# A change to a kernel

A Trainium2 kernel in raw Bass. Each change is traced through the code before it is run; then its result is given, and at the end why.

## The inputs

From the reference program:

~~~python
D_MODEL = 1024
BATCH = 1
SEQ = 1024
DEPTH = 2
D_PLE = 256
N_MIXERS = 2
GDN_HEADS = 8
GDN_DK = 128
GDN_DV = 128
GDN_CONV = 4
GDN_CHUNK = 64
GDN_QK = GDN_HEADS * GDN_DK
GDN_V = GDN_HEADS * GDN_DV
GDN_IN = 2 * GDN_QK + 2 * GDN_V + 2 * GDN_HEADS
FOX_HEADS = 16
FOX_DH = 64
FOX_BLOCK = 128
FOX_W = FOX_HEADS * FOX_DH
FOX_IN = 4 * FOX_W + FOX_HEADS
N_GDN = (DEPTH + 1) // 2
N_FOX = DEPTH // 2
DN_ALPHA = (2 * DEPTH) ** 0.25
DN_BETA = (8 * DEPTH) ** -0.25
LN_EPS = 1e-5
RMS_EPS = 1e-6
kernel_name = 'hybrid_gdn_fox_deepnorm_ple'
F32 = jnp.float32
_drawn_inputs = setup_inputs
def setup_inputs(seed: int = 0) -> dict:
    key = jax.random.key(seed)
    ks = jax.random.split(key, 20)
    nrm = jax.random.normal
    x = nrm(ks[0], (BATCH, SEQ, D_MODEL), F32)
    p = nrm(ks[1], (DEPTH, BATCH, SEQ, D_PLE), F32)
    ln_g = 1.0 + 0.02 * nrm(ks[2], (DEPTH, D_MODEL), F32)
    ln_b = 0.02 * nrm(ks[3], (DEPTH, D_MODEL), F32)
    ple_w_gate = nrm(ks[4], (DEPTH, D_MODEL, D_MODEL), F32) * D_MODEL ** -0.5
    ple_w_proj = nrm(ks[5], (DEPTH, D_PLE, D_MODEL), F32) * D_PLE ** -0.5
    gdn_w_in = nrm(ks[6], (N_GDN, D_MODEL, GDN_IN), F32) * D_MODEL ** -0.5
    gdn_conv_w = nrm(ks[7], (N_GDN, GDN_CONV, 2 * GDN_QK + GDN_V), F32) * GDN_CONV ** -0.5
    gdn_a_log = jnp.log(jax.random.uniform(ks[8], (N_GDN, GDN_HEADS), F32, 1.0, 16.0))
    dt = jnp.exp(jax.random.uniform(ks[9], (N_GDN, GDN_HEADS), F32, np.log(1e-3), np.log(1e-1)))
    gdn_dt_bias = dt + jnp.log(-jnp.expm1(-dt))
    gdn_norm_g = 1.0 + 0.02 * nrm(ks[10], (N_GDN, GDN_DV), F32)
    gdn_w_out = nrm(ks[11], (N_GDN, GDN_V, D_MODEL), F32) * (GDN_V ** -0.5) * DN_BETA
    fox_w_in = nrm(ks[12], (N_FOX, D_MODEL, FOX_IN), F32) * D_MODEL ** -0.5
    fox_b_f = jax.random.uniform(ks[13], (N_FOX, FOX_HEADS), F32, 1.0, 5.0)
    fox_q_norm_g = 1.0 + 0.02 * nrm(ks[14], (N_FOX, FOX_DH), F32)
    fox_k_norm_g = 1.0 + 0.02 * nrm(ks[15], (N_FOX, FOX_DH), F32)
    fox_w_out = nrm(ks[16], (N_FOX, FOX_W, D_MODEL), F32) * (FOX_W ** -0.5) * DN_BETA
    return {'x': x, 'p': p, 'ln_g': ln_g, 'ln_b': ln_b, 'ple_w_gate': ple_w_gate,
            'ple_w_proj': ple_w_proj, 'gdn_w_in': gdn_w_in, 'gdn_conv_w': gdn_conv_w,
            'gdn_a_log': gdn_a_log, 'gdn_dt_bias': gdn_dt_bias, 'gdn_norm_g': gdn_norm_g,
            'gdn_w_out': gdn_w_out, 'fox_w_in': fox_w_in, 'fox_b_f': fox_b_f,
            'fox_q_norm_g': fox_q_norm_g, 'fox_k_norm_g': fox_k_norm_g, 'fox_w_out': fox_w_out}
def setup_inputs(seed=0):
    import zlib
    import numpy as np
    out = dict(_drawn_inputs(seed))
    spreads = {}
    factors = {'gdn_norm_g': 8.0, 'fox_q_norm_g': 8.0, 'fox_k_norm_g': 8.0}
    for name, (base, spread) in spreads.items():
        noise = np.random.default_rng([zlib.crc32(name.encode()), seed]).standard_normal(out[name].shape)
        drawn = base * np.exp(spread * noise) if base else spread * noise
        out[name] = __import__('jax').numpy.asarray(drawn.astype(out[name].dtype))
    for name, factor in factors.items():
        out[name] = (out[name] * factor).astype(out[name].dtype)
    return out
~~~

## The kernel

This version passes the check below. Parts that the changes do not touch are left out, as marked.

~~~python
import numpy as np
from contextlib import ExitStack
import concourse.bass as bass
from concourse import mybir
F32 = mybir.dt.float32
F32R = mybir.dt.float32r
ALU = mybir.AluOpType
ACT = mybir.ActivationFunctionType
P = 128
D = 1024
T = 1024
KT = D // P
NT = T // P
HALF = 512
H = 8
DK = 128
TAPS = 4
# ... lines 18 to 23 left out
class Phase(ExitStack):
# ... lines 25 to 27 left out
    def sb(self, name, shape, dtype=F32):
        return self.enter_context(self.nc.sbuf_tensor(f"{self.name}_{name}", shape, dtype))
    def ps(self, name, shape):
        return self.enter_context(self.nc.psum_tensor(f"{self.name}_{name}", shape, F32))
    def sem(self, name):
        self.semaphores.append(self.nc.alloc_semaphore(f"{self.name}_{name}"))
        return self.semaphores[-1]
# ... lines 35 to 47 left out
class Step:
    def __init__(self, engine, own):
        self.engine, self.own, self.value = engine, own, {}
    def __call__(self, instruction, signal=None, ends=True):
        if not ends:
            return
        sem = self.own if signal is None else signal
# ... lines 55 to 59 left out
        step(pool.affine_select(out=ap, in_=ap, compare_op=compare, fill=fill, base=base,
                                pattern=pattern, channel_multiplier=multiplier))
    step(pool.memset(c["ident"][:], 0.0))
    step(pool.affine_select(out=c["ident"][:], in_=c["ident"][:], compare_op=ALU.not_equal, fill=1.0, base=0,
                            pattern=[[-1, P]], channel_multiplier=1), ident_made)
    step(pool.memset(c["tri"][:], 1.0))
    step(pool.affine_select(out=c["tri"][:], in_=c["tri"][:], compare_op=ALU.is_ge, fill=0.0, base=0,
                            pattern=[[1, P]], channel_multiplier=-1), ident_made)
# ... lines 68 to 74 left out
    step(pool.affine_select(out=view, in_=view, compare_op=ALU.not_equal, fill=-1.0, base=-1,
                            pattern=[[-2, P // 2]], channel_multiplier=1))
# ... lines 77 to 85 left out
def warm_up(pe, c, bank, rounds=9):
# ... lines 87 to 143 left out
def delta_net(nc, past, c, ring, turned_input, after, xh, xl, gates, w_in, gate_bias, a_log_dram, conv_w, norm_g, g_rows_dram, weights, qkvz_space, o_t,
              w_out, residual):
    with Phase(nc, "gdn", past) as ph:
        sb, ps, sem = ph.sb, ph.ps, ph.sem
# ... lines 148 to 220 left out
        def columns(j):
# ... lines 222 to 333 left out
        def _(pe):
# ... lines 335 to 386 left out
            def part_work(s):
# ... lines 388 to 396 left out
                for n, k in steps:
                    t, cols = n // 2, slice(n % 2 * HALF, (n % 2 + 1) * HALF)
# ... lines 399 to 410 left out
            def column_sums(outs, src, signal):
# ... lines 412 to 414 left out
                mm.then_inc(signal, 1)
            def turn(out, src, signal, chunks):
                for n in chunks:
                    mm = pe.transpose(out[:, chunk(n)], src[:, chunk(n)], c["ident"][:])
                mm.then_inc(signal, 1)
# ... lines 420 to 530 left out
        def _(act):
# ... lines 532 to 537 left out
            def take_unit(it, u):
# ... lines 539 to 553 left out
                step(act.activation(qkvz[:, it % 2, kind, half * HALF:(half + 1) * HALF], unit[n % 2][:], ACT.Copy,
                                    scale=taps[:, TAPS - 1, kind * H + it:kind * H + it + 1]), unit_taken)
# ... lines 556 to 576 left out
            def root(out, sums, signal, scale, bias):
                nc.scalar.preload_act_table_set("natural_log_exp_and_others")
                for half, part in enumerate(sums):
                    step(act.activation(out[:, half * HALF:(half + 1) * HALF], part, ACT.Ln, bias=bias,
                                        scale=scale))
# ... lines 582 to 631 left out
            for it in range(H + 1):
                p = it - 1
                for s in range(STEPS):
# ... lines 635 to 647 left out
                    if s == AT_KEYS:
                        act.wait_ge(k_turned, p + 1)
                        for n in range(NT):
                            step(act.activation(k_rows[:, chunk(n)], w0[:, chunk(n)], ACT.Copy,
                                                scale=gates["k_decay"][:, n, p:p + 1]),
# ... lines 653 to 656 left out
                    if s == AT_VALUES:
                        act.wait_ge(v_turned, p + 1)
                        for n in range(NT):
                            step(act.activation(v_rows[:, chunk(n)], w1[:, chunk(n)], ACT.Copy,
                                                scale=gates["beta"][:, n, p:p + 1]),
# ... lines 662 to 687 left out
        def _(dve):
# ... lines 689 to 708 left out
            def gate_work(s):
# ... lines 710 to 724 left out
                if s == AT_G_SUMS:
# ... lines 726 to 730 left out
                    step(dve.scalar_tensor_tensor(gates["neg_beta_eg"][:], gates["neg_beta_eg"][:], -1.0,
                                                  gates["beta"][:], ALU.mult, ALU.mult))
            def convolve(it, u, part):
# ... lines 734 to 741 left out
                step(dve.scalar_tensor_tensor(out, shifted, weight, out, ALU.mult, ALU.add),
                     conv_made if part == TAPS - 1 else None)
            def own_work(h, s):
                if s == AT_DECAYS:
                    dve.wait_ge(masks_made, 1)
                    dve.wait_ge(g_loaded, 16 * (h + 1))
                    for n in range(NT):
                        step(dve.scalar_tensor_tensor(lower[:, chunk(n)], g_rows[:, chunk(n)],
                                                      gates["g"][:, n, h:h + 1], c["above_big"][:],
# ... lines 751 to 753 left out
                    for n in range(NT):
                        step(dve.scalar_tensor_tensor(att_t[:, chunk(n)], g_rows[:, chunk(n)],
                                                      gates["g"][:, n, h:h + 1], c["below_neg"][:],
                                                      ALU.subtract, ALU.min), exponents, n == NT - 1)
            def head_work(p, s):
                if s == AT_KK:
                    dve.wait_ge(kk_made, p + 1)
                    dve.wait_ge(decays, 2 * p + 1)
                    for g in range(2):
                        for n in range(4 * g, 4 * g + 4):
                            step(dve.scalar_tensor_tensor(lower[:, chunk(n)], w2[:, chunk(n)],
                                                          gates["beta"][:, n, p:p + 1], lower[:, chunk(n)],
                                                          ALU.mult, ALU.mult), None, n % 4 == 3)
                    for m in range(2):
                        for b in range(2):
# ... lines 769 to 772 left out
                            step(dve.tensor_tensor(to, source, below, ALU.mult))
                            step(dve.tensor_tensor(to, to, one, ALU.add), inv2_made if m and b else None)
                if s == AT_O_NORM:
                    dve.wait_ge(o_rms, p + 1)
                    dve.wait_ge(z_ready, p + 1)
                    step(dve.scalar_tensor_tensor(o_t[:, p], o_t[:, p], gain[:, 0:1], eg[:], ALU.mult, ALU.mult))
                    step(dve.tensor_tensor(o_t[:, p], o_t[:, p], qkvz[:, p % 2, 3], ALU.mult), o_done)
                if s == AT_QK:
                    dve.wait_ge(qk_made, p + 1)
                    dve.wait_ge(decays, 2 * p + 2)
                    step(dve.tensor_tensor(att_t[:, 0:HALF], w1[:, 0:HALF], att_t[:, 0:HALF], ALU.mult))
                    step(dve.tensor_tensor(att_t[:, HALF:T], w1[:, HALF:T], att_t[:, HALF:T], ALU.mult), att_made)
                level, what = (s - AT_LEVELS) // 2, (s - AT_LEVELS) % 2
                if 0 <= level < LEVELS:
                    last = level == LEVELS - 1
                    if what == 0:
                        dve.wait_ge(y_product, LEVELS * p + level + 1)
                        if last:
                            step(dve.tensor_scalar(y[:], w2[:, HALF:HALF + T // 4], -1.0, None, ALU.mult), y_made)
                        else:
                            mask = c["level_mask"][:, level].unsqueeze(1).to_broadcast([P, NT // 2, P // 4])
                            for b in range(2):
                                step(dve.tensor_tensor(y[:, b * P:(b + 1) * P].rearrange("p (n t) -> p n t", t=P // 4),
                                                       w2[:, b * HALF:b * HALF + P].rearrange("p (n t) -> p n t", t=P // 4),
                                                       mask, ALU.mult), y_made if b else None)
                    if what == 1:
                        dve.wait_ge(x_product, LEVELS * p + level + 1)
                        for m in range(2):
# ... lines 801 to 804 left out
                            else:
                                x = inv_t[:].rearrange("p (q m n two t) -> p q m n two t", q=NT // 2, m=2, two=2, t=2 << level)[:, :, m, :, 1]
                                new = w1[:, m * HALF:m * HALF + P].rearrange("p (q n t) -> p q n t", q=NT // 2, t=2 << level)
                                step(dve.tensor_tensor(x, x, new, ALU.add), x_made if m else None)
                n, what = (s - AT_CHUNKS) // 3, (s - AT_CHUNKS) % 3
                if 0 <= n < NT and s >= AT_CHUNKS:
                    if what == 0 and n:
                        dve.wait_ge(ks_made, (NT - 1) * p + n)
                        step(dve.scalar_tensor_tensor(rest[:], w2[:, 0:P], gates["neg_beta_eg"][:, n, p:p + 1],
                                                      v_rows[:, chunk(n)], ALU.mult, ALU.add), rest_made)
# ... lines 815 to 817 left out
                    if what == 2 and n < NT - 1:
# ... lines 819 to 821 left out
                        else:
                            new = dve.scalar_tensor_tensor(state[:, (n + 1) % 2], state[:, n % 2],
                                                           gates["last"][:, n, p:p + 1], w1[:, 0:P], ALU.mult, ALU.add)
                        step(new, s_made)
            def take_part(n):
                t, cols = n // 2, slice(n % 2 * HALF, (n % 2 + 1) * HALF)
                dve.wait_ge(part_made, n + 1)
                dve.wait_ge(old_loaded[t % 2], 16 * (t // 2 + 1))
                step(dve.scalar_tensor_tensor(qkvz_space[:, t, cols], old(t)[:, cols], ALPHA, unit[n % 2][:],
                                              ALU.mult, ALU.add), part_taken)
# ... lines 832 to 846 left out
def mixer_out(nc, past, c, ring, ahead, after, o, parts, residual, w_out, ln_g, ln_b, w_hi, w_lo, x1, final, weights, lead, more, name):
    with Phase(nc, name, past) as ph:
        sb, ps, sem = ph.sb, ph.ps, ph.sem
# ... lines 850 to 852 left out
        old = sb("old", [P, 2, D])
        mixed = sb("mixed", [P, 2, D])
        gain, shift = sb("gain", [P, D]), sb("shift", [P, D])
        stats, moments = sb("stats", [P, 2, 2, 6]), sb("moments", [P, 2, 2])
        rstd, eps = sb("rstd", [P, 2]), sb("eps", [P, 1])
        out = [ps(f"y{n}", [P, D]) for n in range(4)]
# ... lines 859 to 865 left out
        eps_made, half_made = sem("eps_made"), sem("half_made")
# ... lines 867 to 878 left out
        def _(sp):
# ... lines 880 to 884 left out
            if not parts:
                for n in range(RAW, 2 * KT):
                    k, cols = n // 2, slice(n % 2 * HALF, (n % 2 + 1) * HALF)
                    sp.wait_ge(w_low, n - RAW + 1)
                    sp.dma_start(w_raw[:, n % RAW], w_out[k * P:(k + 1) * P, cols]).then_inc(w_loaded[n % RAW], 16)
# ... lines 890 to 901 left out
        def _(pe):
            def multiply(i, k, halves=(0, 1)):
                if i >= 4:
                    pe.wait_ge(mixed_made, i - 3)
                y = out[i % 4]
                for half in halves:
                    if k not in own_ks(turns[i], half):
                        continue
                    first = k == own_ks(turns[i], half)[0]
                    cols = slice(half * HALF, (half + 1) * HALF)
                    pe.matmul(y[:, cols], o_hi[:, i % OB, k, :], w_hi[:, k, cols], start=first, stop=False)
                    pe.matmul(y[:, cols], o_hi[:, i % OB, k, :], w_lo[:, k, cols], start=False, stop=False)
                    mm = pe.matmul(y[:, cols], o_lo[:, i % OB, k, :], w_hi[:, k, cols], start=False,
                                   stop=(k == KT - 1))
                if k == KT - 1:
                    mm.then_inc(y_made if half else half_made, 1)
            warm_up(pe, c, out[3], 4 if parts else 9)
            if not parts:
                pe.wait_ge(o_low, pieces_before(1))
                for k in range(KT):
                    pe.wait_ge(w_low, 2 * k + 2)
                    multiply(0, k)
                    if k == 0:
                        pe.wait_ge(o_low, pieces_before(2))
                    multiply(1, k)
            for i in range(0 if parts else 2, NT):
                pe.wait_ge(o_low, pieces_before(i + 1))
                if i == NT - 1:
                    for half in range(2):
                        for k in range(KT):
                            multiply(i, k, (half,))
                    break
                for k in range(KT):
                    multiply(i, k)
            pe.wait_ge(mixed_made, 5)
            warm_up(pe, c, out[0], 7 if parts else 6)
        def halves(i):
            t = turns[i]
            for n, ks in enumerate(pieces(i)):
                yield pieces_before(i) + n, ks, o[:, ks, t * P:(t + 1) * P]
        @block.scalar
        def _(act):
            step = Step(act, act_step)
            def o_part(t):
                if t >= OB:
                    act.wait_ge(y_made, t - OB + 1)
                for n, ks, src in halves(t):
# ... lines 949 to 952 left out
            for k in range(KT):
# ... lines 954 to 959 left out
                for n in (2 * k, 2 * k + 1):
                    if n >= RAW:
                        act.wait_ge(w_loaded[n % RAW], 16 * (n // RAW))
                    cols = slice(n % 2 * HALF, (n % 2 + 1) * HALF)
                    step(act.activation(w_hi[:, k, cols], w_raw[:, n % RAW], ACT.Copy), w_high)
# ... lines 965 to 969 left out
            for t in range(NT - 1):
# ... lines 971 to 975 left out
                step(act.activation(r, r, ACT.Exp, scale=-0.5), rstd_made)
# ... lines 977 to 979 left out
        def _(dve):
            step = Step(dve, dve_step)
            step(dve.memset(eps[:], LN_EPS), eps_made)
            def o_part(t):
                for n, ks, src in halves(t):
# ... lines 985 to 987 left out
            for k in range(KT):
# ... lines 989 to 992 left out
                for n in (2 * k, 2 * k + 1):
                    cols = slice(n % 2 * HALF, (n % 2 + 1) * HALF)
                    dve.wait_ge(w_high, n + 1)
                    step(dve.tensor_tensor(w_lo[:, k, cols], w_raw[:, n % RAW], w_hi[:, k, cols].bitcast(F32),
                                           ALU.subtract), w_low)
            o_part(2)
            for i, t in enumerate(turns):
# ... lines 1000 to 1006 left out
                for half in range(2):
                    cols = slice(half * HALF, (half + 1) * HALF)
                    if half == 0 and i == NT - 1:
                        dve.wait_ge(half_made, 1)
                    else:
                        dve.wait_ge(y_made, i + 1)
                    row = (x1[:, t] if i == NT - 1 else mixed[:, b])[:, cols]
                    if 2 * t + half < parts:
                        mix = dve.tensor_tensor(row, x1[:, t, cols], out[i % 4][:, cols], ALU.add)
                    else:
                        mix = dve.scalar_tensor_tensor(row, old[:, whole.index(t) % 2, cols], ALPHA,
                                                       out[i % 4][:, cols], ALU.mult, ALU.add)
# ... lines 1019 to 1025 left out
                if i == NT - 2:
                    step(dve.scalar_tensor_tensor(mixed[:, b], mixed[:, b], moments[:, b, 0:1], gain[:], ALU.subtract, ALU.mult))
                    step(dve.scalar_tensor_tensor(x1[:, t], mixed[:, b], rstd[:, b:b + 1], shift[:], ALU.mult, ALU.add))
                    continue
                step(dve.tensor_scalar(mixed[:, b], mixed[:, b], moments[:, b, 0:1], rstd[:, b:b + 1],
                                       ALU.subtract, ALU.mult))
                if i == 0:
                    dve.wait_ge(ln_loaded, 32)
                step(dve.tensor_tensor(mixed[:, b], mixed[:, b], gain[:], ALU.mult), scaled)
        @block.gpsimd
        def _(pool):
# ... lines 1037 to 1040 left out
            if parts:
                lead_row()
            pool.wait_ge(ln_loaded, 32)
            for i in range(NT - 2):
                pool.wait_ge(scaled, i + 1)
# ... lines 1046 to 1051 stand in the diff
        sb, ps, sem = ph.sb, ph.ps, ph.sem
        KW = KP + KT
        FIRST, LOADED = 2, 4
        w_hi, w_lo = sb("w_hi", [P, KT, D], F32R), sb("w_lo", [P, KT, D], F32R)
        lead_hi, lead_lo = (by_rows(w) for w in weights)
        row_hi, row_lo = weights
        p_hi, p_lo = sb("p_hi", [P, KP, P], F32R), sb("p_lo", [P, KP, P], F32R)
        a_hi, a_lo = spare
        gain, shift = sb("gain", [P, D]), sb("shift", [P, D])
        p_tile = sb("p_tile", [P, 2, KP, P])
        stats, eps = sb("stats", [P, 2, 6]), sb("eps", [P, 1])
        tanh = sb("tanh", [P, HALF])
        more_raw = sb("more_raw", [P, MORE_RAW, HALF])
        flip = [ps(f"flip{n}", [P, HALF]) for n in range(2)]
        gate = [ps(f"gate{n}", [P, D]) for n in range(2)]
        proj = ps("proj", [P, D])
        raw = [half_rows(ring)[:, n] for n in (2, 3, 0, 1)] + [more_raw[:, n] for n in range(MORE_RAW)]
        RAW = len(raw)
        w_loaded = [sem(f"w_loaded{n}") for n in range(RAW)]
        p_loaded = [sem(f"p_loaded{n}") for n in range(2)]
        act_step, dve_step = sem("act_step"), sem("dve_step")
# ... lines 1073 to 1079 stand in the diff
        row_high, row_low = sem("row_high"), sem("row_low")
        eps_made, var_made, rstd_made = sem("eps_made"), sem("var_made"), sem("rstd_made")
        block = ph.block()
        last = xh is None
        def p_raw(t):
            return p_tile[:, t % 2] if t else p_first[:]
        def part(k, cols):
            return (lead_hi[:, k, cols], lead_lo[:, k, cols]) if k < KP else (w_hi[:, k - KP, cols], w_lo[:, k - KP, cols])
# ... lines 1088 to 1090 left out
        for t in range(2, NT):
            pieces += two("x2", t - 2) if not last else []
            pieces += two("x1", t + 1) if t + 1 < NT else []
        if not last:
            pieces += two("x2", NT - 2)
        order = {piece: n for n, piece in enumerate(pieces)}
        def bank(n):
            return gate[1][:, (n - 2) * HALF:(n - 1) * HALF] if n in (2, 3) else flip[n % 2][:]
# ... lines 1099 to 1101 left out
        def targets(piece):
            kind, t, half = piece
            if kind == "x1":
                return [a[:, 4 * half:4 * half + 4, t * P:(t + 1) * P] for a in (a_hi, a_lo)]
            return [a[:, 4 * half:4 * half + 4, t * P:(t + 1) * P] for a in (xh, xl)]
        @block.sync
        def _(sp):
            def load_w(n):
                k, m, cols = n // 2, n - FIRST, slice(n % 2 * HALF, (n % 2 + 1) * HALF)
                if m >= RAW:
                    sp.wait_ge(w_low, m - RAW + 1)
                sp.dma_start(raw[m % RAW], w_gate[(k - KP) * P:(k - KP + 1) * P, cols]).then_inc(w_loaded[m % RAW], 16)
# ... lines 1114 to 1122 left out
            if after:
                sp.wait_ge(w_low, 2 * KW - FIRST)
                after.start(sp)
            for t in range(NT):
# ... lines 1127 to 1136 stand in the diff
                n = order[piece]
                if n >= 4:
                    pe.wait_ge(low, n - 1)
                if piece[0] == "x2":
                    pe.wait_ge(half_used, 2 * piece[1] + 2)
                if piece[0] == "x1" and piece[1] == NT - 1:
                    pe.wait_ge(normal, 1)
                for j, src in enumerate(source(piece)):
                    mm = pe.transpose(bank(n)[:, j * P:(j + 1) * P], src, c["ident"][:])
                mm.then_inc(flipped, 1)
            def flip_both(kind, t):
# ... lines 1148 to 1156 stand in the diff
                    mm = pe.matmul(out[:, cols], lo, own_hi, start=False, stop=end)
                return mm
            def project(t):
                pe.wait_ge(p_low, t + 1)
                if t >= 1:
                    pe.wait_ge(proj_used, 2 * t)
                for k in range(KP):
                    if t == 0 and k:
# ... lines 1165 to 1178 stand in the diff
            for k in range(KT):
                pe.wait_ge(w_low, 2 * (KP + k + 1) - FIRST)
                gates(0, k)
                if k < KT - 2:
                    gates(1, k)
            flip_both("x1", 2)
            gates(1, KT - 2)
            gates(1, KT - 1)
# ... lines 1187 to 1193 stand in the diff
                        project(t - 1)
                    if k == 4 and not ends:
                        flip_both("x1", t + 1)
                    if k == 6 and ends:
# ... lines 1198 to 1206 stand in the diff
        @block.scalar
        def _(act):
            step = Step(act, act_step)
            def high_part(piece):
                n = order[piece]
                if piece[0] == "x1" and piece[1] >= 2:
                    act.wait_ge(gate_made, piece[1] - 1)
# ... lines 1214 to 1217 left out
            def high_p(t):
                if t:
                    act.wait_ge(p_loaded[t % 2], 16 * ((t + 1) // 2))
                    act.wait_ge(proj_made, t)
                else:
                    more.arrive(act)
                step(act.activation(p_hi[:], p_raw(t), ACT.Copy), p_high)
            def high_parts(kind, t):
                if kind == "x1" or not last:
# ... lines 1227 to 1240 stand in the diff
                    if m >= LOADED:
                        act.wait_ge(w_loaded[m % RAW], 16 * (m // RAW + (0 if m % RAW < LOADED else 1)))
                    step(act.activation(part(k, slice(n % 2 * HALF, (n % 2 + 1) * HALF))[0], raw[m % RAW], ACT.Copy),
                         w_high)
            def high_rows():
                after.arrive(act)
                act.wait_ge(proj_made, NT)
                for m in range(LEAD_ROWS):
                    step(act.activation(row_hi[:, m], half_rows(ring)[:, m], ACT.Copy), row_high)
            def last_root():
# ... lines 1251 to 1253 left out
                step(act.activation(final[:, 2:3], final[:, 2:3], ACT.Exp, scale=-0.5), rstd_made)
            high_p(0)
            for k in range(1, KP):
                high_weights(k)
            high_parts("x1", 0)
            high_weights(KP)
            high_parts("x1", 1)
            for k in range(KP + 1, KW):
                high_weights(k)
                if k == KP + 2:
                    high_p(1)
                if k == KP + 4:
                    last_root()
            sigmoid(0, 0)
            high_parts("x1", 2)
            sigmoid(0, 1)
            for t in range(2, NT):
                high_parts("x2", t - 2)
                sigmoid(t - 1, 0)
                high_p(t)
                if t + 1 < NT:
                    high_part(("x1", t + 1, 0))
# ... lines 1276 to 1286 stand in the diff
            def low_part(piece):
                n = order[piece]
                dve.wait_ge(high, n + 1)
                hi, lo = targets(piece)
                width = len(source(piece))
                step(dve.tensor_tensor(lo, bank(n)[:, 0:width * P].rearrange("p (k t) -> p k t", t=P),
                                       hi.bitcast(F32), ALU.subtract), low)
            def low_p(t):
                dve.wait_ge(p_high, t + 1)
                step(dve.tensor_tensor(p_lo[:], p_raw(t), p_hi[:].bitcast(F32), ALU.subtract),
                     p_low)
            def low_parts(kind, t):
                if kind == "x1" or not last:
                    low_part((kind, t, 0))
# ... lines 1301 to 1311 stand in the diff
                step(dve.bn_aggr(final[:, 0:2], stats[:]), var_made)
            def normalise_final():
                row = x1[:, NT - 1]
                dve.wait_ge(ln_loaded, 32)
                dve.wait_ge(rstd_made, 1)
                step(dve.scalar_tensor_tensor(row, row, final[:, 0:1], gain[:], ALU.subtract, ALU.mult))
                step(dve.scalar_tensor_tensor(row, row, final[:, 2:3], shift[:], ALU.mult, ALU.add), normal)
            def low_weights(k):
                for n in (2 * k, 2 * k + 1):
                    hi, lo = part(k, slice(n % 2 * HALF, (n % 2 + 1) * HALF))
                    dve.wait_ge(w_high, n - FIRST + 1)
                    step(dve.tensor_tensor(lo, raw[(n - FIRST) % RAW], hi.bitcast(F32), ALU.subtract), w_low)
# ... lines 1324 to 1329 left out
            for k in range(1, KP):
                low_weights(k)
            low_parts("x1", 0)
            low_weights(KP)
            low_parts("x1", 1)
            for k in range(KP + 1, KW):
                low_weights(k)
                if k == KP + 2:
                    low_p(1)
                if k == KP + 3:
                    last_moments()
            add(0, 0)
            low_parts("x1", 2)
            add(0, 1)
            for t in range(2, NT):
                low_parts("x2", t - 2)
                if t == 4:
                    normalise_final()
                add(t - 1, 0)
                low_p(t)
                if t + 1 < NT:
                    low_part(("x1", t + 1, 0))
# ... lines 1352 to 1362 stand in the diff
PAIRS = FH // 2
WIDTH = FH * DH
def fox_values(nc, past, c, ring, ahead, after, xh, xl, w_in, b_f, c_rows, values, gate_z, weights, x2_stored, spare, quarter_row):
    with Phase(nc, "fv", past) as ph:
        sb, ps, sem = ph.sb, ph.ps, ph.sem
        KH, NW, SLOTS, ROUNDS = KT // 2, HALF // 2, 4, 2 * KT
# ... lines 1369 to 1387 left out
        bank = [ps(f"bank{n}", [P, HALF]) for n in range(8)]
# ... lines 1389 to 1400 left out
        abs_made, exp_made, rows_made, stored = sem("abs_made"), sem("exp_made"), sem("rows_made"), sem("stored")
# ... lines 1402 to 1426 left out
        def tokens(i, k):
            if i in (M1, M2, M3):
                ks, cols = (k if i == M1 else KH + k), slice(HALF, T) if i == M3 else slice(0, HALF)
                return xh[:, ks, cols], xl[:, ks, cols]
# ... lines 1431 to 1439 left out
        def _(sp):
# ... lines 1441 to 1443 left out
            def load_row(m):
                cols = slice(2 * WIDTH + m // KT * HALF, 2 * WIDTH + (m // KT + 1) * HALF)
                if m >= SLOTS + LEAD_ROWS:
                    sp.wait_ge(row_low, m - SLOTS - LEAD_ROWS + 1)
                sp.dma_start(row_raw[:, m % SLOTS], w_in[m % KT * P:(m % KT + 1) * P, cols]
# ... lines 1449 to 1486 left out
            sp.dma_start(c_rows, rows[:]).then_inc(stored, 16)
            sp.wait_ge(stored, 16)
        @block.tensor
        def _(pe):
            def value_round(m):
# ... lines 1492 to 1494 left out
                for t in range(NT):
# ... lines 1496 to 1499 left out
                    ts, end = slice(t * P, (t + 1) * P), k == KT - 1
                    pe.matmul(bank[t][:], xh[:, k, ts], w_hi[:, m % SLOTS], start=(k == 0), stop=False)
                    pe.matmul(bank[t][:], xh[:, k, ts], w_lo[:, m % SLOTS], start=False, stop=False)
                    mm = pe.matmul(bank[t][:], xl[:, k, ts], w_hi[:, m % SLOTS], start=False, stop=end)
                    if end:
                        mm.then_inc(v_made, 1)
                    elif t == NT - 1:
                        mm.then_inc(round_made, 1)
            def wait_for_bank(h, i, j):
# ... lines 1509 to 1514 left out
                elif i == M2:
                    pe.wait_ge(copied, copies + j + 1)
                elif i == M5:
                    pe.wait_ge(copied, copies + 2 + j + 1)
                elif i == M6:
# ... lines 1520 to 1523 left out
                elif i == M7:
                    pe.wait_ge(added, adds + 2 + j + 1)
                elif i == M4:
# ... lines 1527 to 1529 left out
            def product(h, i):
# ... lines 1531 to 1534 left out
                for j in range(2):
                    wait_for_bank(h, i, j)
                    out, js = bank[group(h, i) + j][:], slice(j * P, (j + 1) * P)
                    for k in range(KH):
                        x_hi, x_lo = tokens(i, k)
                        begin, end = i in (M1, M6, M5) and k == 0, k == KH - 1
                        pe.matmul(out, z_hi[:, b, k, js], x_hi, start=begin, stop=False, skip_group_check=True)
                        pe.matmul(out, z_hi[:, b, k, js], x_lo, start=False, stop=False, skip_group_check=True)
                        mm = pe.matmul(out, z_lo[:, b, k, js], x_hi, start=False, stop=end, skip_group_check=True)
# ... lines 1544 to 1590 left out
        def _(act):
# ... lines 1592 to 1597 left out
            def high_tokens(n):
                for part, ks in enumerate(parts()):
                    act.wait_ge(t_made, 2 * n + part + 1)
                    step(act.activation(t_hi[:, n, ks], t_raw[n][:, ks], ACT.Copy), t_high)
            def lead_columns():
                after[0].arrive(act)
                act.wait_ge(made, 2 * (2 * PRODUCTS - 1))
# ... lines 1605 to 1611 stand in the diff
            def high(h, i):
                g = PRODUCTS * h + i
                if i == M1:
                    act.wait_ge(pair_loaded[h % 2], 16 * (h + 1))
                elif i == M2:
                    act.wait_ge(pair_loaded[1 - h % 2], 16 * (h + 1))
                elif i == M5:
                    act.wait_ge(mixed, MIXES * h + 3)
                elif i == M7:
                    act.wait_ge(mixed, MIXES * h + 5)
                elif i == M6:
                    act.wait_ge(mixed, MIXES * h + 7)
                elif i == M4:
# ... lines 1625 to 1683 left out
        def _(dve):
# ... lines 1685 to 1695 left out
            def first_mixes(h):
                dve.wait_ge(corner_loaded, 32 * (h + 1))
                dve.wait_ge(extra_loaded, 32 * (2 * h + 1))
                for own, other in ((own_rows[:, 0:2], corner[0]), (own_rows[:, 2:3], corner[1][:, 0:1]),
                                   (last_row, corner[1][:, 1:2])):
                    step(dve.tensor_tensor(own, other, own, ALU.add), mixed)
# ... lines 1702 to 1709 left out
            def quarter(k_half, t_half, ks):
                rows_, cols = slice(k_half * KH + ks.start, k_half * KH + ks.stop), slice(t_half * HALF, (t_half + 1) * HALF)
                return xh[:, rows_, cols].bitcast(F32), xl[:, rows_, cols].bitcast(F32)
            def difference(n, ks, a, b):
                to = t_raw[n][:, ks]
                step(dve.tensor_tensor(to, a[0], b[0], ALU.subtract))
                step(dve.tensor_tensor(to, to, a[1], ALU.add))
                step(dve.tensor_tensor(to, to, b[1], ALU.subtract), t_made)
            def less(n, ks, a, b):
                to = t_raw[n][:, ks]
                step(dve.tensor_tensor(to, a[0], b, ALU.subtract))
                step(dve.tensor_tensor(to, to, a[1], ALU.add), t_made)
            def mix_tokens(n, part):
# ... lines 1723 to 1725 left out
                elif n == 1:
                    less(1, ks, quarter(1, 1, ks), t_raw[0][:, ks])
                elif n == 2:
# ... lines 1729 to 1731 left out
            def low_tokens(n):
                for part, ks in enumerate(parts()):
# ... lines 1734 to 1736 left out
            def add(h, i):
                n, t = {M5: (1, 1), M6: (0, 1), M7: (1, 1), M4: (1, 0), M3: (0, 1)}[i]
                for j in range(2):
                    dve.wait_ge(made, made_by(h, i, j))
                    if i == M5:
                        dve.wait_ge(copied, 4 * h + j + 1)
                    to = place(h, n, t, j)
                    other = place(h, 1, 0, j) if i in (M5, M6) else to
                    step(dve.tensor_tensor(to, bank[group(h, i) + j][:], other, ALU.add), added)
            def gate_logs():
                dve.wait_ge(f_made, 1)
                small_bank = bank[NT - 1][:, 0:F].rearrange("p (t h) -> p t h", h=FH)
                step(dve.tensor_tensor(work[0], small_bank, bias.unsqueeze(1).to_broadcast([P, NT, FH]), ALU.add))
                step(dve.scalar_tensor_tensor(work[1], work[0], -1.0, work[0], ALU.mult, ALU.min), abs_made)
# ... lines 1751 to 1753 left out
            def gate_log_ends():
                step(dve.scalar_tensor_tensor(work[2], logs, 2.0, work[1], ALU.add, ALU.mult))
                step(dve.scalar_tensor_tensor(logs, work[0], 0.0, work[2], ALU.min, ALU.subtract), f_log)
            def gate_totals():
# ... lines 1758 to 1762 left out
                for t in range(1, NT - 1):
                    step(dve.tensor_tensor(before[:, t], before[:, t], before[:, t - 1], ALU.add))
                step(dve.tensor_copy(c_all[:, 0], own[:, 0]))
                step(dve.tensor_tensor(c_all[:, 1:NT], own[:, 1:NT], before[:, 0:NT - 1], ALU.add), c_ready)
            for half in range(2):
                dve.wait_ge(tile_high, half + 1)
                hi, lo = tile_part(half)
                step(dve.tensor_tensor(lo, tile_bank(half), hi.bitcast(F32), ALU.subtract), tile_low)
# ... lines 1771 to 1782 left out
            for h in range(PANELS):
                for i in range(PRODUCTS):
# ... lines 1785 to 1804 left out
                    if i >= M5:
                        add(h, i)
# ... lines 1807 to 1811 left out
def fox_attention(nc, past, c, ring, ahead, after, xh, xl, w_in, q_gain, k_gain, c_rows, values, gate_z, weights):
    with Phase(nc, "fa", past) as ph:
        sb, ps, sem = ph.sb, ph.ps, ph.sem
# ... lines 1815 to 1821 left out
        top, total, share = sb("top", [P, 4]), sb("total", [P, 2, NT, 2]), sb("share", [P, 4, 2])
# ... lines 1823 to 1863 left out
        def columns(j):
# ... lines 1865 to 1875 left out
        def _(sp):
            def load(j):
                if j > 2:
                    sp.wait_ge(w_low, j - 2)
                sp.dma_start(w_raw[:, j % 2], w_in[:, columns(j)].rearrange("(k p) n -> p k n", p=P)
# ... lines 1881 to 1887 left out
            for n, g in enumerate((q_gain, k_gain)):
# ... lines 1889 to 1900 left out
        def _(pool):
# ... lines 1902 to 1914 left out
            def cross(p, kind):
# ... lines 1916 to 1918 left out
                for head in (1, 0):
                    pool.wait_ge(unit_taken, 4 * p + 2 * kind + 2 - head)
                    own = heads_half(p, kind, head, 1 - head)
                    step(pool.tensor_tensor(squares[kind][quarter(head, 1 - head)], own, own, ALU.mult),
# ... lines 1923 to 1937 left out
        def _(pe):
# ... lines 1939 to 1977 left out
            def score(p, e):
# ... lines 1979 to 1984 left out
                for at in range(0, width, HALF):
                    end = min(width, at + HALF)
# ... lines 1987 to 2004 left out
            def weigh(p, b):
# ... lines 2006 to 2009 left out
                for j in range(2 * b + 2):
                    lo = P if j == 2 * b + 1 else 0
# ... lines 2012 to 2061 left out
        def _(act):
# ... lines 2063 to 2085 left out
            def square(p, kind):
                if p:
                    act.wait_ge(weighed, 4 * (p - 1) + 2 + kind)
                for n in range(2):
                    step(act.activation(squares[kind][quarter(n, n)], heads_half(p, kind, n, n), ACT.Square),
                         squared if n else None, ends=bool(n))
# ... lines 2092 to 2142 left out
        def _(dve):
# ... lines 2144 to 2167 left out
            def gate(p, part):
# ... lines 2169 to 2199 left out
def build_program(nc, a, out):
    g_rows = nc.dram_tensor("g_rows_scratch", (NT * H, P), F32, kind="Internal").ap()
    c_rows = nc.dram_tensor("c_rows_scratch", (NT * FH, P), F32, kind="Internal").ap()
    x2 = nc.dram_tensor("x2_scratch", (T, D), F32, kind="Internal").ap()
    with ExitStack() as ctx:
        x2_stored = ctx.enter_context(nc.semaphore("x2_stored"))
        output_stored = ctx.enter_context(nc.semaphore("output_stored"))
        sb = lambda n, s, d=F32: ctx.enter_context(nc.sbuf_tensor(n, s, d))
# ... lines 2208 to 2210 left out
        x1 = sb("x1", [P, NT, D])
# ... lines 2212 to 2218 left out
        def columns(w, starts):
# ... lines 2220 to 2232 left out
        with ExitStack() as gdn:
            sb1 = lambda n, s, d=F32: gdn.enter_context(nc.sbuf_tensor(n, s, d))
            o_t = sb1("o_t", [P, H, T])
            with ExitStack() as masks:
                sb2 = lambda n, s, d=F32: masks.enter_context(nc.sbuf_tensor(n, s, d))
# ... lines 2238 to 2241 left out
                gates = {n: sb2(f"gates_{n}", [P, NT, H]) for n in ("beta", "g", "neg_beta_eg", "k_decay", "last")}
# ... lines 2243 to 2279 left out
~~~

## The check

Each version is built for the chip and then run in the instruction-level simulator with its race detector on. The run must end, and the outputs must be finite and agree with the reference within bounds. A version can fail by a data race, a semaphore race, a deadlock, NaN or inf, wrong values, a read of memory that it has not written, or a refusal by the build. The simulator fills memory that was never written with NaN and refuses most reads of bytes that still belong to an earlier tile.

## Change 1, to the kernel above

~~~diff
--- before.py
+++ after.py
@@ -1046,6 +1046,11 @@
                 step(pool.tensor_tensor(x1[:, turns[i]], mixed[:, i % 2], shift[:], ALU.add), x_made)
                 if i == 4 and not parts:
                     lead_row()
+HALVES = (slice(0, HALF), slice(HALF, D))
+LAST_PARTS = (slice(0, HALF), slice(HALF, HALF + HALF // 2), slice(HALF + HALF // 2, D))
+STORES = 16 * (NT - 1 + len(LAST_PARTS))
+def own_part(cols):
+    return slice(cols.start % HALF, (cols.stop - 1) % HALF + 1)
 def gated_embedding(nc, past, c, ring, ahead, after, x1, p_turned, w_gate, w_proj, out_dram, xh, xl, stored, final, ln_g, ln_b, spare, weights, more, p_first, name):
     KP = p_turned.shape[0] // P
     with Phase(nc, name, past) as ph:
@@ -1073,7 +1078,7 @@
         w_high, w_low = sem("w_high"), sem("w_low")
         flipped, high, low = sem("flipped"), sem("high"), sem("low")
         p_high, p_low = sem("p_high"), sem("p_low")
-        half_made = sem("half_made")
+        half_made, quarter_made = sem("half_made"), sem("quarter_made")
         ln_loaded, normal = sem("ln_loaded"), sem("normal")
         proj_made, gate_made, tanh_made, proj_used, half_used = (
             sem("proj_made"), sem("gate_made"), sem("tanh_made"), sem("proj_used"), sem("half_used"))
@@ -1127,10 +1132,14 @@
                 if t + 2 < NT:
                     sp.wait_ge(p_low, t + 1)
                     load_p(t + 2)
-                sp.wait_ge(half_used, 2 * t + 2)
-                sp.dma_start(out_dram[t * P:(t + 1) * P, :], x1[:, t]).then_inc(stored, 16)
+                if t < NT - 1:
+                    sp.wait_ge(half_used, 2 * t + 2)
+                    sp.dma_start(out_dram[t * P:(t + 1) * P, :], x1[:, t]).then_inc(stored, 16)
+            for n, cols in enumerate(LAST_PARTS):
+                sp.wait_ge(half_used, 2 * NT - 1 + n)
+                sp.dma_start(out_dram[(NT - 1) * P:NT * P, cols], x1[:, NT - 1, cols]).then_inc(stored, 16)
             if last:
-                sp.wait_ge(stored, 16 * NT)
+                sp.wait_ge(stored, STORES)
         @block.tensor
         def _(pe):
             def flip_piece(piece):
@@ -1148,9 +1157,8 @@
                 if kind == "x1" or not last:
                     flip_piece((kind, t, 0))
                     flip_piece((kind, t, 1))
-            def multiply(out, hi, lo, k, first, end, halves=(0, 1)):
-                for half in halves:
-                    cols = slice(half * HALF, (half + 1) * HALF)
+            def multiply(out, hi, lo, k, first, end, columns=(HALVES[0], HALVES[1])):
+                for cols in columns:
                     own_hi, own_lo = part(k, cols)
                     pe.matmul(out[:, cols], hi, own_hi, start=first, stop=False)
                     pe.matmul(out[:, cols], hi, own_lo, start=False, stop=False)
@@ -1165,14 +1173,14 @@
                         pe.wait_ge(w_low, 2 * (k + 1) - FIRST)
                     mm = multiply(proj, p_hi[:, k], p_lo[:, k], k, k == 0, k == KP - 1)
                 mm.then_inc(proj_made, 1)
-            def gates(t, k, halves=(0, 1)):
+            def gates(t, k, columns=(HALVES[0], HALVES[1]), signal=None):
                 if k == 0:
                     pe.wait_ge(low, order[("x1", t, 1)] + 1)
                     if t >= 2:
                         pe.wait_ge(tanh_made, 2 * t - 2)
-                mm = multiply(gate[t % 2], a_hi[:, k, t * P:(t + 1) * P], a_lo[:, k, t * P:(t + 1) * P], KP + k, k == 0, k == KT - 1, halves)
+                mm = multiply(gate[t % 2], a_hi[:, k, t * P:(t + 1) * P], a_lo[:, k, t * P:(t + 1) * P], KP + k, k == 0, k == KT - 1, columns)
                 if k == KT - 1:
-                    mm.then_inc(gate_made if 1 in halves else half_made, 1)
+                    mm.then_inc(gate_made if signal is None else signal, 1)
             flip_both("x1", 0)
             flip_both("x1", 1)
             project(0)
@@ -1187,7 +1195,10 @@
             for t in range(2, NT):
                 ends = t == NT - 1
                 for k in range(KT):
-                    gates(t, k, (0,) if ends else (0, 1))
+                    if ends:
+                        gates(t, k, LAST_PARTS[0:1], half_made)
+                    else:
+                        gates(t, k)
                     if k == 1:
                         flip_both("x2", t - 2)
                     if k == 2:
@@ -1198,9 +1209,10 @@
                         project(t)
                 if ends:
                     for k in range(KT):
-                        gates(t, k, (1,))
-                        if k == 4:
-                            flip_both("x2", NT - 2)
+                        gates(t, k, LAST_PARTS[1:2], quarter_made)
+                    flip_both("x2", NT - 2)
+                    for k in range(KT):
+                        gates(t, k, LAST_PARTS[2:3])
             if not last:
                 pe.wait_ge(tanh_made, 2 * NT - 2)
                 warm_up(pe, c, gate[0], 12)
@@ -1227,14 +1239,21 @@
                     high_part((kind, t, 0))
                     high_part((kind, t, 1))
             def sigmoid(t, half):
-                if t == NT - 1 and half == 0:
+                act.wait_ge(gate_made, t + 1)
+                if 2 * t + half:
+                    act.wait_ge(half_used, 2 * t + half)
+                step(act.activation(tanh[:], gate[t % 2][:, HALVES[half]], ACT.Tanh, scale=0.5),
+                     tanh_made)
+            def last_sigmoid(n):
+                t, cols = NT - 1, LAST_PARTS[n]
+                if n == 0:
                     act.wait_ge(half_made, 1)
+                elif n == 1:
+                    act.wait_ge(quarter_made, 1)
                 else:
                     act.wait_ge(gate_made, t + 1)
-                if 2 * t + half:
-                    act.wait_ge(half_used, 2 * t + half)
-                step(act.activation(tanh[:], gate[t % 2][:, half * HALF:(half + 1) * HALF], ACT.Tanh, scale=0.5),
-                     tanh_made)
+                act.wait_ge(half_used, 2 * t if n == 0 else 2 * t + 1)
+                step(act.activation(tanh[:, own_part(cols)], gate[t % 2][:, cols], ACT.Tanh, scale=0.5), tanh_made)
             def high_weights(k):
                 for n in (2 * k, 2 * k + 1):
                     m = n - FIRST
@@ -1276,11 +1295,12 @@
                 sigmoid(t - 1, 1)
                 if t + 1 < NT:
                     high_part(("x1", t + 1, 1))
-            sigmoid(NT - 1, 0)
+            last_sigmoid(0)
             if not last:
                 high_rows()
+            last_sigmoid(1)
             high_parts("x2", NT - 2)
-            sigmoid(NT - 1, 1)
+            last_sigmoid(2)
         @block.vector
         def _(dve):
             step = Step(dve, dve_step)
@@ -1301,11 +1321,18 @@
                     low_part((kind, t, 1))
             def add(t, half):
                 dve.wait_ge(proj_made, t + 1)
-                cols = slice(half * HALF, (half + 1) * HALF)
+                cols = HALVES[half]
                 dve.wait_ge(tanh_made, 2 * t + half + 1)
                 step(dve.scalar_tensor_tensor(tanh[:], tanh[:], 1.0, proj[:, cols], ALU.add, ALU.mult), proj_used)
                 step(dve.scalar_tensor_tensor(x1[:, t, cols], tanh[:], 0.5, x1[:, t, cols], ALU.mult, ALU.add),
                      half_used)
+            def last_add(n):
+                t, cols = NT - 1, LAST_PARTS[n]
+                share = tanh[:, own_part(cols)]
+                dve.wait_ge(proj_made, t + 1)
+                dve.wait_ge(tanh_made, 2 * t + n + 1)
+                step(dve.scalar_tensor_tensor(share, share, 1.0, proj[:, cols], ALU.add, ALU.mult))
+                step(dve.scalar_tensor_tensor(x1[:, t, cols], share, 0.5, x1[:, t, cols], ALU.mult, ALU.add), half_used)
             def last_moments():
                 for half in range(2):
                     step(dve.bn_stats(stats[:, half], x1[:, NT - 1, half * HALF:(half + 1) * HALF]))
@@ -1352,11 +1379,12 @@
                 add(t - 1, 1)
                 if t + 1 < NT:
                     low_part(("x1", t + 1, 1))
-            add(NT - 1, 0)
+            last_add(0)
             if not last:
                 low_rows()
+            last_add(1)
             low_parts("x2", NT - 2)
-            add(NT - 1, 1)
+            last_add(2)
 BF16 = mybir.dt.bfloat16
 FH = 16
 DH = 64
@@ -1605,7 +1633,7 @@
                 step(act.activation(lead_hi[:, 0], column_blocks(ring)[:, 0], ACT.Copy), lead_high)
             def take_values(n):
                 if n == 0:
-                    act.wait_ge(x2_stored, 16 * NT)
+                    act.wait_ge(x2_stored, STORES)
                 for t in range(NT):
                     act.wait_ge(v_made, n * NT + t + 1)
                     step(act.activation(values[:, t, n * HALF:(n + 1) * HALF], bank[t][:], ACT.Copy), v_taken)
~~~

### Trace

1. Hunks in order.
   - Module level: adds `HALVES`, `LAST_PARTS` (0:512, 512:768, 768:1024), `STORES` = 16*(7+3) = 160, and `own_part`.
   - Semaphores: adds `quarter_made`.
   - Sync queue: tile 7 is stored in three column parts instead of one DMA, and the final wait becomes `STORES`.
   - Tensor queue: `multiply` and `gates` take column slices, and `gates` a `signal`. Tile 7 goes through k three times, into `gate[1]` columns 0:512, 512:768 and 768:1024. `flip_both("x2", 6)` stands between the second and third.
   - Scalar queue: `sigmoid` loses its tile 7 case, and `last_sigmoid(n)` is new, over parts of `tanh`.
   - Vector queue: `last_add(n)` is new.
   - Order on both of those queues: part 0, rows, part 1, x2 pieces, part 2.
   - `fox_values`: `x2_stored` is awaited at `STORES`.

2. Slices. `own_part(0:512)`: 0 and 511 % 512 + 1 = 512, so 0:512. `own_part(512:768)`: 0 and 767 % 512 + 1 = 256, so 0:256. `own_part(768:1024)`: 256 and 1023 % 512 + 1 = 512, so 256:512. All fit `tanh` [P, 512], and the operand widths are 512, 256 and 256 on both sides. `part(k, cols)` takes any slice, and `w_hi`/`w_lo` columns 512:1024 were loaded whole.

3. `half_used`. `add` on tiles 0 to 6 brings it to 14, and `last_add` gives 15, 16, 17. The stores wait for `2 * NT - 1 + n` = 15, 16, 17, so each follows its own x1 columns. While part 0 is stored, the vector engine writes columns 512:768, which are different bytes. The x2 flip of tile 6 waits for 2*6+2 = 14, which is reached by `add(6, 1)`.

4. `tanh`. Is it overwritten while it is still read? `last_sigmoid(0)` waits for `half_used` 14, so `add(6, 1)` has ended. Parts 1 and 2 wait for 15, so `last_add(0)` has ended with its read of 0:512. Part 2 does not wait for `last_add(1)`, but it writes 256:512 while that one uses 0:256. The line `2 * t if n == 0 else 2 * t + 1` closes it. `tanh_made` rises to 15, 16, 17, and `last_add` waits for `2 * t + n + 1` = 15, 16, 17.

5. `proj_used`. `last_add` no longer raises it. The last printed wait is `pe.wait_ge(proj_used, 2 * t)` in `project(7)`, value 14, met by `add(6, 1)`. The two instructions of `last_add` form a read-after-write on the vector engine. The first goes through `step` with the own semaphore; the body of `Step` is left out, and `last_moments` shows the same form of call with no signal.

6. Stores. Tiles 0 to 6 give 7*16 and tile 7 gives 3*16, in all 160 = `STORES`. Both printed waits use it, and neither uses an intermediate value, so the DMAs sharing `stored` do no harm there. Any further wait on it in left-out lines is not visible.

7. Deadlock. The tensor queue raises `half_made` at k = 7 of part 0, `quarter_made` at the end of part 1, then flips x2 tile 6. Those pieces are the last two of `order`, N-2 and N-1, and `pe.wait_ge(low, n - 1)` asks for N-3 and N-2. The x2 pieces of tile 5 are N-4 and N-3, and `low_parts("x2", 5)` ran at the head of the t = 7 trip, so `low` is at N-2 without any last part. The scalar queue's `high_parts("x2", 6)` needs these flips, which wait for nothing after `last_sigmoid(1)`. `gate_made` reaches 8 at the end of part 2, and `last_sigmoid(2)` waits for 8. No cycle is visible.

8. PSUM bank of the last parts. `gate` tiles are [P, 1024] fp32, 4096 bytes, two banks of 2048. With the tile starting on a bank, columns 0:512 are the first bank and 512:1024 the second. So `LAST_PARTS[1]` and `LAST_PARTS[2]` lie in one bank, the second of `gate[1]`, over all 128 partitions. Before the change the two portions were whole banks.

9. Who touches that bank after `quarter_made`? The scalar engine: `act.wait_ge(quarter_made, 1)`, then an activation reading `gate[1][:, 512:768]`. The tensor engine: `gates(t, k, LAST_PARTS[2:3])`, whose k = 0 matmul writes `gate[1][:, 768:1024]`. Does something make those matmuls wait for the read? `gates` at k = 0 waits for `low` at tile 7's x1 pieces and for `tanh_made` at `2 * t - 2` = 12. That value is met by `sigmoid(5, 1)`; ordering after `last_sigmoid(1)` would need 16. By step 7 the intervening flips do not order it either. The accesses are unordered.

10. Do they meet in time? In the `last` phase `flip_both` is skipped by `if kind == "x1" or not last`, and `high_rows` is skipped too. The tensor queue passes straight from the 24 matmuls of part 1 to the 24 of part 2. The scalar engine reads once `quarter_made` is 1 and `half_used` is 15. Part 1 is 24*256/2.4, about 2.6 µs, long enough for `last_sigmoid(0)` and most or all of the short `last_add(0)`. The read thus falls within the 2.6 µs of part 2. In the first embedding the eight transposes may let the read slip in before, but on no wait. The Trainium skill's page "PSUM — Partial Sum Buffer" says that a TensorE write and a ScalarE read on one bank and quadrant at once collide even at disjoint columns, and asks for guarding by bank.

11. Values, collision aside. The `start=True` of part 2 clears the written bits of the whole bank, part 1's columns included. Part 1 has by then had its k = 7 matmuls and accumulates no more, and the same page states that only bits are cleared, not data. In the old order `flip_both` stood inside an open accumulation but used the flip banks; that remains harmless.

12. Weighing. Slices, `tanh` reuse, semaphore totals, store ranges and queue order hold on the printed lines. One fault stands: tensor writes to 768:1024 and the scalar read of 512:768 of the second bank of `gate[1]`, with no wait between, likely to overlap in time in the last embedding. A checker that compared only bytes would let it through, which leaves some doubt. The forecast is a PSUM bank conflict, reported as a data race.

Verdict before the run: it fails with a data race (chance of passing: 27 in 100).

### Result

The version failed with a data race.

~~~text
PsumBankConflict: PSUM bank conflict (core 0): Activation READ(e0_gate1) and the earlier PE WRITE(e0_gate1) both use PSUM bank 5, partitions 0-31, and nothing orders them: the earlier instruction is PE instruction #4828 and engine Activation is only synchronized with PE instructions through #4808.
Prior Instruction I-9856 :  PE Matmult out=[dt.float32@e0_gate1_set+768:[[1024, 128], [1, 256]]] in=[dt.float32r@e0_w_hi_set+3840:[[8192, 128], [1, 256]], dt.float32r@part_lo_set+3968:[[8192, 128], [1, 128]]] start_tensor_calc=False stop_tensor_calc=False tile_size=(128, 128) tile_position=(0, 0) 
Current Instruction I-10134 : ACT Activation wait:S[e0_half_used]>=15 out=[dt.float32@e0_tanh_set:[[512, 128], [1, 256]]] in=[dt.float32@e0_gate1_set+512:[[1024, 128], [1, 256]], 0, 0.5, 0] func=ActivationFunctionType.Tanh  update:S[e0_tanh_made]++1
~~~

## Trying a fix

Step 9 found it: the PE write from `gates(t, k, LAST_PARTS[2:3])` and the Activation read at `e0_gate1_set+512` share PSUM bank 5, here already in `e0`. The third pass needs `tanh_made` at 16, as `last_sigmoid(1)` leaves it, which keeps the parts and their order.

~~~diff
--- before.py
+++ after.py
@@ -1212,4 +1212,5 @@
                         gates(t, k, LAST_PARTS[1:2], quarter_made)
                     flip_both("x2", NT - 2)
+                    pe.wait_ge(tanh_made, 2 * NT)
                     for k in range(KT):
                         gates(t, k, LAST_PARTS[2:3])
~~~

Tiles 0 to 6 give 14 counts, `last_sigmoid(0)` and `last_sigmoid(1)` give 16, so the third pass follows the read. Those activations need `half_made`, `quarter_made`, `half_used` 15 and, through `last_add(0)`, `project(7)`, all issued before the wait; the x2 flips also precede it. No cycle is visible. The left-out bodies of `Step` and `low_rows`, and any left-out wait on `x2_stored`, are the remaining risk. Chance of passing: 86 in 100.

The patched version passed the check.

The run confirms the added wait under the check; the patched version was not run on a chip. The patch cures the fault and keeps all three parts. It gives up the overlap of the third pass with `last_sigmoid(1)`, and in the first embedding with `high_rows()` before it. The try's list of what the activations need leaves `high_rows()` out: in the first embedding it runs before `last_sigmoid(1)` and waits for `proj_made` at 8, which `project(7)` raises, and in `after.arrive(act)`, whose body is left out. That the new wait closes no cycle there rests on the passing run.

## Why change 1 failed

The deciding rule is the one on the Trainium skill's page "PSUM — Partial Sum Buffer": a TensorE write and a ScalarE read need ordering by bank and quadrant, even at disjoint columns. Before the change each half of tile 7 filled a bank of its own, so no later matmul of the tile wrote the bank being read. The page states that an actual overlap on a chip raises an error and mostly gives wrong read data.

The trace in hindsight. The forecast was right. Step 9 decided it, and step 8 placed both parts in one bank.

Step 10 was timing guesswork: it put the overlap in the last embedding and allowed that in the first the read may "slip in before". The message names `e0`, likely the first embedding. There `high_rows()` stands before `last_sigmoid(1)` on the scalar queue, a delay step 10 left out.

The result settles step 12's doubt about a checker that "compared only bytes": this one checks banks. Step 5 leaned on the left-out body of `Step`, and step 10 on an assumed matmul rate for float32r. The patched version's pass bears out steps 5 to 7 under the check.

To carry over. When a matmul output is split into parts narrower than a PSUM bank so that another engine can read one part early, check that the next part's matmuls either wait for that read or write another bank or other quadrants. If they move to another tile, check the wait for that tile's last reader.
